# A change to a kernel

A Trainium2 kernel in Tile. Each change is traced through the code before it is run; then its result is given, and at the end why.

## The inputs

From the reference program:

~~~python
D_MODEL = 1024
BATCH = 1
SEQ = 512
DEPTH = 1
DEC_BATCH = 8
DEC_SEQ = 8
PAST_LEN = 4096
PAGE_SIZE = 128
N_HEADS = 8
QK_NOPE = 64
QK_ROPE = 32
QK_HEAD = QK_NOPE + QK_ROPE
V_HEAD = 64
Q_LORA = 384
KV_LORA = 256
ROPE_THETA = 10000.0
ATTN_SCALE = QK_HEAD ** -0.5
Q_BLOCK = 128
CONV_DIM = 512
CONV_WIDTH = 3
D_FF = int(math.ceil(8 * D_MODEL / 3 / 256)) * 256
ALPHA = (2.0 * DEPTH) ** 0.25
BETA = (8.0 * DEPTH) ** -0.25
LN_EPS = 1e-5
RMS_EPS = 1e-6
SPLITS = [Q_LORA, Q_LORA + KV_LORA, Q_LORA + KV_LORA + QK_ROPE, Q_LORA + KV_LORA + QK_ROPE + 3 * CONV_DIM]
N_IN = SPLITS[-1] + 2 * D_MODEL
kernel_name = 'hybrid_mla_shortconv_adaln_deepnorm_step'
_first_inputs = setup_inputs
_narrow_inputs = setup_inputs
~~~

The reference program's inputs, by name, type and shape:

~~~text
x_prompt: float32 [1, 512, 1024]
x_sample: float32 [8, 8, 1024]
cache_kv_latent: float32 [1, 320, 128, 256]
cache_k_rope: float32 [1, 320, 128, 32]
state_conv: float32 [1, 8, 2, 512]
page_table: int32 [8, 32]
c_prompt: float32 [1, 1024]
c_sample: float32 [8, 1024]
w_ada: float32 [1, 1024, 6144]
b_ada: float32 [1, 6144]
w_in: float32 [1, 1024, 4256]
q_norm_g: float32 [1, 384]
kv_norm_g: float32 [1, 256]
w_uq: float32 [1, 384, 768]
w_ukv: float32 [1, 256, 8, 128]
w_oa: float32 [1, 512, 1024]
conv_w: float32 [1, 3, 512]
w_oc: float32 [1, 512, 1024]
w_o: float32 [1, 1024, 1024]
ln1_g: float32 [1, 1024]
ln1_b: float32 [1, 1024]
w_ff1: float32 [1, 1024, 2816]
w_ff3: float32 [1, 1024, 2816]
w_ff2: float32 [1, 2816, 1024]
ln2_g: float32 [1, 1024]
ln2_b: float32 [1, 1024]
~~~

## The kernel

This version passes the check below. Parts that the changes do not touch are left out, as marked.

~~~python
# ... lines 1 to 3 stand in the diff
F32 = mybir.dt.float32
F32R = mybir.dt.float32r
I32 = mybir.dt.int32
AF = mybir.ActivationFunctionType
ALU = mybir.AluOpType
AX = mybir.AxisListType
PSUM = bass.MemoryType.PSUM
D = 1024
SEQ = 512
NB = 8
NT = 8
NS = NB * NT
T = SEQ + NS
HT = T // 2
PB = SEQ - HT
HEADS = 8
QL = 384
KVL = 256
CD = 512
DFF = 2816
KFF = DFF // 128
PAST = 4096
PAGE = 128
# ... lines 27 to 32 stand in the diff
LN_EPS = 1e-5
RMS_EPS = 1e-6
NEG = -1e30
MULT, ADD, SUB, MAX = ALU.mult, ALU.add, ALU.subtract, ALU.max
V_BADA, V_QG, V_KVG, V_CW, V_L1G, V_L1B, V_L2G, V_L2B, NV = 0, 48, 51, 53, 65, 73, 81, 89, 97
def build(tc, a):
    nc = tc.nc
    n_pool = a["page"].shape[0]
    mm = nc.tensor.matmul
    dma = nc.sync.dma_start
# ... lines 43 to 46 left out
    def tt(out, in0, in1, op, eng=None):
        (eng or v).tensor_tensor(out=out, in0=in0, in1=in1, op=op)
    def split(src, hi, lo, eng=None):
        act(hi, src)
        tt(lo, src, hi.bitcast(F32), SUB, eng)
    pools = []
    def pool(name, **kw):
        p = tc.tile_pool(name=name, bufs=1, reuse_waits="tile", **kw)
        t = p.__enter__()
        pools.append((p, t))
        return t
    def close(t):
        p, u = pools.pop([x[1] for x in pools].index(t))
        p.__exit__(None, None, None)
# ... lines 61 to 64 left out
        return psp.tile([128, 512], F32, tag="sc", bufs=3, name="sc")
    def ps_pv():
        return psp.tile([128, 512], F32, tag="pv", bufs=2, name="pv")
    base = pool("base")
    ident = base.tile([128, 128], F32, name="ident")
# ... lines 70 to 83 stand in the diff
            else:
                hi, lo = (wp[0].tile([128, step], F32R, tag=x, bufs=wp[1], name=x)[:, :m] for x in ("wh", "wl"))
            split(raw[:, :m], hi, lo, eng)
            out.append((hi, lo))
        return out
    def mm3(ps, wh, wl, xh, xl, start, stop):
        mm(ps, lhsT=wl, rhs=xh, start=start, stop=False)
        mm(ps, lhsT=wh, rhs=xl, start=False, stop=False)
        mm(ps, lhsT=wh, rhs=xh, start=False, stop=stop)
# ... lines 93 to 95 left out
    def gpart(pss, piece, xss, c0, ks, n):
        for ps, xs in zip(pss, xss):
            for i, k in enumerate(ks):
                c = slice(c0 + 128 * i, c0 + 128 * i + 128)
                mm3(ps[:, :HT], piece[0][:, c], piece[1][:, c], *xs[k], k == 0, k == n - 1)
    def gemm(pss, w, xss, k0=0):
        per, n = w[0][0].shape[1] // 128, len(xss[0])
        for q in range(0, n, per):
            gpart(pss, w[(k0 + q) // per], xss, (k0 + q) % per * 128, range(q, min(q + per, n)), n)
    def halves(t):
        return [(t[:, 0, k], t[:, 1, k]) for k in range(t.shape[2])]
    def bc8(ap):
        return ap.unsqueeze(2).to_broadcast([128, NB, NT])
    def s88(ap):
        return ap.rearrange("p (b t) -> p b t", t=NT)
    def rsqrt(p, vv, out):
        s = p.tile([128, HT], F32, tag="rs", bufs=1, name="rs")
        r = p.tile([128, HT], F32, tag="rr", bufs=1, name="rr")
        for f in (lambda: nc.scalar.preload_act_table_set("natural_log_exp_and_others"),
                  lambda: nc.scalar.activation(out=s, in_=vv, func=AF.Ln),
                  lambda: nc.scalar.activation(out=r, in_=s, func=AF.Exp, scale=-0.5)):
            tc.keep_in_program_order(f())
        tt(s, r, r, MULT)
        tt(s, s, vv, MULT)
        v.tensor_scalar(out=s, in0=s, scalar1=-0.5, scalar2=1.5, op0=MULT, op1=ADD)
        tt(out, r, s, MULT)
    def rms(p, ps, out, n):
        vv = p.tile([128, HT], F32, tag="rv", bufs=1, name="rv")
        v.tensor_scalar(out=vv, in0=ps, scalar1=D / n, scalar2=RMS_EPS, op0=MULT, op1=ADD)
        rsqrt(p, vv, out)
    OT = pool("ot", side="right")
    oTh = OT.tile([128, 4, T], F32R, name="oTh")
    oTl = OT.tile([128, 4, T], F32R, name="oTl")
    YP = pool("y", side="right")
    ytile = YP.tile([128, 2, 4, T], F32R, tag="y", bufs=1, name="yt")
    keep = pool("keep")
    qs2 = keep.tile([128, 2, HEADS, NS], F32, name="qs2")
    qsn, qsr = qs2[:, 0], qs2[:, 1]
    krn = keep.tile([128, NS], F32R, name="krn")
# ... lines 135 to 147 stand in the diff
        acc = (ps or ps_acc)()
        for k in range(8):
            wa = p.tile([128, 1024], F32, tag="wa", bufs=bufs, name="wa")
            dma(out=wa, in_=a["w_ada"][u, k])
            for j in range(4):
                mm(acc[32 * j:32 * j + 32, :256], lhsT=sil[:, k], rhs=wa[:, 256 * j:256 * j + 256],
                   start=k == 0, stop=k == 7)
            yield
        act(adas, acc[:, :256])
        pt = (ps or ps_sc)()
        for q in range(2):
            nc.tensor.transpose(pt[:, 128 * q:128 * q + 128], adas[:, 128 * q:128 * q + 128], ident)
        bb = vec[:, V_BADA + 8 * u:V_BADA + 8 * u + 8].rearrange("p (j q) -> p j q", q=2)
        aa = ada[:, u].rearrange("p (j q) r -> p j q r", q=2)
        for q in range(2):
            tt(aa[:, :, q], pt[:, 128 * q:128 * q + 128].rearrange("p (j r) -> p j r", r=32)[:, :, 0:9],
               bb[:, :, q].unsqueeze(2).to_broadcast([128, 4, 9]), ADD)
        if u in (0, 1):
            v.tensor_scalar(out=ada[:, u, 4:8], in0=ada[:, u, 4:8], scalar1=1.0, scalar2=None, op0=ADD)
        if u == 4:
            v.tensor_scalar(out=ada[:, u], in0=ada[:, u], scalar1=1.0, scalar2=None, op0=ADD)
        yield
    x = XP.tile([128, 8, T], F32, name="x")
    HA, HB = htile(), htile()
    hs = (halves(HA), halves(HB))
    first = [[ps_acc(), ps_acc()], [ps_acc(), ps_sc()], [ps_sc(), ps_sc()]]
    for u in range(2):
        for i, _ in enumerate(ada_mm(u, XP, 6, ps_pv)):
            if u == 0 and i == 6:
                dma(out=vec, in_=a["vec"])
                dma(out=ident, in_=a["ident"])
                v.memset(ones, 1.0 / D)
            if i in (6, 7):
                k0 = 4 * u + 2 * (i - 6)
                dma(out=x[:, k0:k0 + 2], in_=a["xT"][:, k0:k0 + 2])
        w1 = [wload(a["w_in"][m][:, 512 * u:512 * u + 512], 512)[0] for m in range(3)]
        for k in range(4 * u, 4 * u + 4):
            sh, sc = ada[:, u, k % 4], ada[:, u, 4 + k % 4]
            hf = XP.tile([128, T], F32, tag="hf", bufs=2, name="hf")
            v.tensor_scalar(out=hf[:, :SEQ], in0=x[:, k, :SEQ], scalar1=sc[:, 0:1], scalar2=sh[:, 0:1],
                            op0=MULT, op1=ADD)
            tt(s88(hf[:, SEQ:]), s88(x[:, k, SEQ:]), bc8(sc[:, 1:9]), MULT, g)
            tt(s88(hf[:, SEQ:]), s88(hf[:, SEQ:]), bc8(sh[:, 1:9]), ADD, g)
            for t, lo in ((HA, 0), (HB, HT)):
                split(hf[:, lo:lo + HT], t[:, 0, k], t[:, 1, k])
# ... lines 193 to 206 stand in the diff
    A2a = pool("a2a")
    kvf = A2a.tile([128, 2, T], F32, name="kvf")
    rst = A2a.tile([128, T], F32, name="rst")
    krt = A2a.tile([128, T], F32, name="krt")
    kra = A2a.tile([128, T], F32, name="kra")
    krb = A2a.tile([128, T], F32, name="krb")
    krh = A2a.tile([128, T], F32R, name="krh")
    krl = A2a.tile([128, T], F32R, name="krl")
    MT = {"kv": (0, 2), "kr": (2, 1), "q": (3, 3), "conv": (6, 12), "gc": (18, 8), "ga": (26, 8)}
    def win(i):
        return wload(a["w_in"][i])
    def dense(w, fn):
        pss = [ps_acc(), ps_acc()]
        gemm(pss, w, hs)
        for h_ in range(2):
            fn(pss[h_][:, :HT], h_, slice(h_ * HT, h_ * HT + HT))
    sls = [slice(0, HT), slice(HT, T)]
    sq = [A2a.tile([128, T], F32, name=f"sq{i}") for i in range(2)]
    for c in range(2):
        for ps, sl in zip(first[c], sls):
            act(kvf[:, c, sl], ps[:, :HT])
            act(sq[c][:, sl], ps[:, :HT], AF.Square)
    for h_ in range(2):
        sl = slice(h_ * HT, h_ * HT + HT)
        tt(sq[0][:, sl], sq[0][:, sl], sq[1][:, sl], ADD)
        ps = ps_sc()
        mm(ps[:, :HT], lhsT=ones, rhs=sq[0][:, sl], start=True, stop=True)
# ... lines 234 to 237 left out
        dma(out=a["lat"][c], in_=kvf[:, c])
        split(kvf[:, c], ckh[:, c], ckl[:, c])
    dma(out=krt, in_=a["krtab"])
    dma(out=nm, in_=a["nm"])
    for ps, sl in zip(first[2], sls):
# ... lines 243 to 246 left out
    dma(out=a["krope"], in_=kra[0:32])
# ... lines 248 to 255 left out
    dma(out=qtab, in_=a["qtab"])
    qf3 = [A2a.tile([128, T], F32, tag="qf3", bufs=2, name="qf3") for c in range(3)]
    qsum = A2a.tile([128, T], F32, name="qsum")
    for c in range(3):
        qg = vec[:, V_QG + c:V_QG + c + 1]
        def ev(ps, h_, sl, c=c, qg=qg):
            s = qsum if c == 0 else sq[1]
            act(s[:, sl], ps, AF.Square)
            if c:
                tt(qsum[:, sl], qsum[:, sl], sq[1][:, sl], ADD, g)
            act(qf3[c][:, sl], ps, AF.Copy, scale=qg)
        dense(win(3 + c), ev)
        split(qf3[c], qlh[:, c], qll[:, c])
    for h_ in range(2):
        sl = slice(h_ * HT, h_ * HT + HT)
        ps = ps_sc()
        mm(ps[:, :HT], lhsT=ones, rhs=qsum[:, sl], start=True, stop=True)
        rms(A2a, ps[:, :HT], rst[:, sl], QL)
        for o in range(2):
            tt(qtab[:, o, sl], qtab[:, o, sl], rst[:, sl], MULT)
    wv = wload(a["w_uv"])
    for tb in range(4):
        ps = ps_sc()
        ts = slice(128 * tb, 128 * tb + 128)
        for c in range(2):
            mm(ps, lhsT=ckl[:, c, ts], rhs=wv[c][0], start=c == 0, stop=False)
            mm(ps, lhsT=ckh[:, c, ts], rhs=wv[c][1], start=False, stop=False)
            mm(ps, lhsT=ckh[:, c, ts], rhs=wv[c][0], start=False, stop=c == 1)
        act(vt[:, tb], ps)
    ps = ps_sc()
    for c in range(2):
# ... lines 287 to 293 stand in the diff
    close(A2a)
    dma(out=st, in_=a["state"])
    def conv_unit(i):
        c0 = MT["conv"][0] + 3 * i
        cs = CV.tile([128, T], F32, tag="cs", bufs=1, name="cs")
        up = CV.tile([128, 594], F32, tag="up", bufs=1, name="up")
        cy = CV.tile([128, 594], F32, tag="cy", bufs=1, name="cy")
        upS = up[:, 514:].rearrange("p (b t) -> p b t", t=NT + 2)
        cyS = cy[:, 514:].rearrange("p (b t) -> p b t", t=NT + 2)
        dense(win(c0), lambda ps, h_, sl: act(cs[:, sl], ps))
        yield 1
        g.memset(up[:, 0:2], 0.0)
        g.tensor_copy(out=upS[:, :, 0:2], in_=st[:, i])
        def ev(ps, h_, sl):
            if h_ == 0:
                tt(up[:, 2:2 + HT], ps, cs[:, sl], MULT)
            else:
                tt(up[:, 2 + HT:514], ps[:, :PB], cs[:, HT:SEQ], MULT)
                tt(upS[:, :, 2:], s88(ps[:, PB:]), s88(cs[:, SEQ:]), MULT)
        dense(win(c0 + 1), ev)
        g.tensor_copy(out=co[:, i, 0:2], in_=up[:, 512:514])
        g.tensor_copy(out=co[:, i, 2:18].rearrange("p (b t) -> p b t", t=2), in_=upS[:, :, NT:])
        wc = [vec[:, V_CW + 3 * i + k:V_CW + 3 * i + k + 1] for k in range(3)]
        v.tensor_scalar(out=cy[:, :592], in0=up[:, 0:592], scalar1=wc[0], scalar2=None, op0=MULT)
        for k in (1, 2):
            v.scalar_tensor_tensor(out=cy[:, :592], in0=up[:, k:592 + k], scalar=wc[k], in1=cy[:, :592],
                                   op0=MULT, op1=ADD)
        yield 1
        yf = cs
        def ev(ps, h_, sl):
            if h_ == 0:
                tt(yf[:, sl], ps, cy[:, sl], MULT)
            else:
                tt(yf[:, HT:SEQ], ps[:, :PB], cy[:, HT:SEQ], MULT)
                tt(s88(yf[:, SEQ:]), s88(ps[:, PB:]), cyS[:, :, :NT], MULT)
        dense(win(c0 + 2), ev)
        split(yf, ytile[:, 0, i], ytile[:, 1, i])
        if i == 3:
            dma(out=a["conv"], in_=co)
        yield 1
    def fill_conv():
        for i in range(4):
            yield from conv_unit(i)
    gates = {}
    def fill_gates():
        gc = gates["gc"]
        for j in range(8):
            dense(win(MT["gc"][0] + j), lambda ps, h_, sl: act(gc[:, j, sl], ps))
            yield 1
        act(gc, gc, AF.Sigmoid)
        for j2 in range(4):
            w = wload(a["w_oc"][j2])
            for jj in range(2):
                j = 2 * j2 + jj
                pss = [ps_acc(), ps_acc()]
                gemm(pss, w, [[(ytile[:, 0, k, sl], ytile[:, 1, k, sl]) for k in range(4)] for sl in sls], 4 * jj)
                for ps, sl in zip(pss, sls):
                    tt(gc[:, j, sl], gc[:, j, sl], ps[:, :HT], MULT)
            yield 1
        ga = gates["ga"] = YP.tile([128, 8, T], F32, tag="y", bufs=1, name="ga")
        for j in range(8):
            dense(win(MT["ga"][0] + j), lambda ps, h_, sl: act(ga[:, j, sl], ps))
            yield 1
        act(ga, ga, AF.Sigmoid)
        yield 1
# ... lines 359 to 381 stand in the diff
        act(qsr[r2, h], qf[r2, SEQ:])
        return qhl
    offs = [0, 128, 384, 768]
    def prompt_units():
        for pr in range(4):
            ps = ps_sc()
            for c in range(2):
                ws = slice(128 * pr, 128 * pr + 128)
                mm3(ps, wukh[:, c, ws], wukl[:, c, ws], ckh[:, c, :SEQ], ckl[:, c, :SEQ], c == 0, c == 1)
            for o in range(2):
                r = slice(64 * o, 64 * o + 64)
                split(ps[r], kts[o][r, 0], kts[o][r, 1])
            Ss = []
            for o in range(2):
                q = q_unit(2 * pr + o)
                kt = kts[o]
                yield 1
                S = A2b.tile([128, 1280], F32, tag="S", bufs=2, name="S")
                Ss.append(S)
                sm = A2b.tile([128, 4, 4], F32, tag="sm", bufs=2, name="sm")
                for i in range(4):
                    n = 128 * (i + 1)
                    ps = ps_sc()
                    qs = slice(128 * i, 128 * i + 128)
                    mm3(ps[:, :n], q[:, 0, qs], q[:, 1, qs], kt[:, 0, :n], kt[:, 1, :n], True, True)
                    v.tensor_tensor_reduce(out=S[:, offs[i]:offs[i] + n], in0=ps[:, :n], in1=mask[:, SEQ - n:],
                                           scale=1.0, scalar=-3e38, op0=ADD, op1=MAX, accum_out=sm[:, 0, i:i + 1])
                v.tensor_scalar(out=sm[:, 1], in0=sm[:, 0], scalar1=-SCALE, scalar2=None, op0=MULT)
                for i in range(4):
                    sl = slice(offs[i], offs[i] + 128 * (i + 1))
                    act(S[:, sl], S[:, sl], AF.Exp, bias=sm[:, 1, i:i + 1], scale=SCALE, accum_out=sm[:, 2, i:i + 1])
                v.reciprocal(out=sm[:, 3], in_=sm[:, 2])
                for i in range(4):
                    sl = slice(offs[i], offs[i] + 128 * (i + 1))
                    v.tensor_scalar(out=S[:, sl], in0=S[:, sl], scalar1=sm[:, 3, i:i + 1], scalar2=None, op0=MULT)
                yield 1
            po = ps_pv()
            for kb in range(4):
                n = SEQ - 128 * kb
                pts = []
                for o in range(2):
                    pt = ps_sc()
                    for i in range(kb, 4):
                        nc.tensor.transpose(pt[:, 128 * (i - kb):128 * (i - kb) + 128],
                                            Ss[o][:, offs[i] + 128 * kb:offs[i] + 128 * kb + 128], ident)
                    pts.append(A2b.tile([128, SEQ], F32, tag="pt", bufs=4, name="pt"))
                    act(pts[o][:, :n], pt[:, :n])
                for o in range(2):
                    h = 2 * pr + o
                    mm(po[64 * o:64 * o + 64, 128 * kb:], lhsT=vt[:, kb, 64 * h:64 * h + 64], rhs=pts[o][:, :n],
# ... lines 432 to 456 stand in the diff
            split(qsn, qsh, qsl)
            qf_ = qr.rearrange("p i a e q -> p (i a) e q")
            zero = sel[:, :NS].unsqueeze(1).to_broadcast([128, 8, NS])
            act(qf_[64:128, :, 0], zero[64:128], scale=0.0)
            act(qf_[0:64, :, 1], zero[0:64], scale=0.0)
            ps = ps_sc()
            mm(ps, lhsT=sel, rhs=qsr, start=True, stop=True)
            for e in range(2):
                src = ps[64 * e:64 * e + 64].rearrange("p (h a e t) -> p e a h t", a=4, e=2, t=NT)[:, e]
                d = qr[64 * e:64 * e + 64].rearrange("p i a e (h t) -> p i e a h t", t=NT)[:, :, e]
                act(d[:, 0], src)
                tt(d[:, 1], src, d[:, 0].bitcast(F32), SUB)
            for c in range(2):
                ps = ps_sc()
                for k in range(4):
                    (wh, wl), w0 = wk[k // 2], 256 * (k % 2) + 128 * c
                    hh = slice(2 * k, 2 * k + 2)
                    mm3(ps[:, 128 * k:128 * k + 128], wh[:, w0:w0 + 128], wl[:, w0:w0 + 128], qsh[:, hh], qsl[:, hh],
# ... lines 475 to 501 stand in the diff
            n = NS if new else GK
            if new:
                smt[pa] = A3.tile([128, 8, NG + 1], F32, tag="sm", bufs=2, name="sm")
                kx = krn
            else:
                krh = A3.tile([128, GK], F32R, tag="krh", bufs=1, name="krh")
                kx = A3.tile([128, GK], F32R, tag="krx", bufs=2, name="krx")
                act(krh, pages["kr"])
                v.scalar_tensor_tensor(out=kx, in0=krh.bitcast(F32), scalar=nm, in1=pages["kr"], op0=MULT, op1=ADD)
            for c in range(2):
                for e in range(2):
                    rhs = cns[:, c] if new else pages[e][:, :, 128 * c:128 * c + 128]
                    mm(ps[rows(e), :n], lhsT=qa[:, c, 2 * pa + e], rhs=rhs, start=c == 0, stop=False)
            for i in (1, 0):
                mm(ps[:, :n], lhsT=qr[:, i, pa].rearrange("p e q -> p (e q)"), rhs=kx, start=False, stop=i == 0)
            return ps
        def values(pa, gg, ps, pages):
            sm = smt[pa]
            mx, gm, nb, ls, ll, cx = [sm[:, i] for i in range(6)]
            g0, g1 = slice(gg, gg + 1), slice(gg + 1, gg + 2)
            new = gg < 0
            k, np_, nj = (NS, NS, 1) if new else (GK, 128, GP)
            S = A3.tile([128, GK], F32, tag="S", bufs=2, name="S")
            if new:
                v.tensor_tensor_reduce(out=S[:, :NS], in0=ps[:, :NS], in1=smask[:, pa], scale=1.0, scalar=-3e38,
                                       op0=ADD, op1=MAX, accum_out=mx[:, g1])
            else:
                v.reduce_max(out=gm[:, g1], in_=ps, axis=AX.X)
                tt(mx[:, g1], mx[:, g0], gm[:, g1], MAX)
            v.tensor_scalar(out=nb[:, g1], in0=mx[:, g1], scalar1=-SCALE, scalar2=None, op0=MULT)
            act(S[:, :k], (S if new else ps)[:, :k], AF.Exp, bias=nb[:, g1], scale=SCALE,
                accum_out=(ll if new else ls)[:, g1])
            pt = ps_sc()
            for j in range(nj):
                nc.tensor.transpose(pt[:np_, 128 * j:128 * j + 128], S[:, np_ * j:np_ * j + np_], ident)
            pT = A3.tile([128, GP, 2, NS], F32, tag="pT", bufs=2, name="pT")
            src = pt[:np_, :128 * nj].rearrange("p (j e q) -> p j e q", j=nj, e=2)
            act(pT[:np_, :nj], src)
            pv = ps_pv()
            for j in range(nj):
                for e in range(2):
                    rhs = cn if new else pages[e][:, j, 256:]
                    mm(pv[rows(e), :KVL], lhsT=pT[:np_, j, e], rhs=rhs, start=j == 0, stop=j == nj - 1)
            if new:
                acct[pa] = A3.tile([128, KVL], F32, tag="acc", bufs=2, name="acc")
                act(acct[pa], pv[:, :KVL])
                return
            act(cx[:, g1], mx[:, g0], AF.Exp, bias=nb[:, g1], scale=SCALE)
            v.scalar_tensor_tensor(out=ll[:, g1], in0=ll[:, g0], scalar=cx[:, g1], in1=ls[:, g1], op0=MULT, op1=ADD)
            acc = acct[pa]
            v.scalar_tensor_tensor(out=acc, in0=acc, scalar=cx[:, g1], in1=pv[:, :KVL], op0=MULT, op1=ADD)
            if gg < NG - 1:
                return
            v.reciprocal(out=sm[:, 7, 0:1], in_=ll[:, NG:NG + 1])
            v.tensor_scalar(out=acc, in0=acc, scalar1=sm[:, 7, 0:1], scalar2=None, op0=MULT)
            pt = ps_sc()
            for c in range(2):
                nc.tensor.transpose(pt[:, 128 * c:128 * c + 128], acc[:, 128 * c:128 * c + 128], ident)
# ... lines 560 to 578 stand in the diff
                ws = slice(128 * pr, 128 * pr + 128)
                hh = slice(8 * c + 2 * pr, 8 * c + 2 * pr + 2)
                mm3(ps[:, 128 * pr:128 * pr + 128], wv[c][0][:, ws], wv[c][1][:, ws], olh[:, hh], oll[:, hh], c == 0, c == 1)
        src = ps.rearrange("p (a e q) -> p e a q", a=4, e=2)
# ... lines 583 to 596 stand in the diff
    def woa(j, eng=None):
        return wload(a["w_oa"][j // 2][:, 512 * (j % 2):512 * (j % 2) + 512], 512, eng=eng)
# ... lines 599 to 606 stand in the diff
            for _ in range(3):
                next(ad, None)
# ... lines 609 to 638 stand in the diff
    xr = XB.tile([128, 8, T], F32, name="xr")
    rst1 = XB.tile([128, T], F32, name="rst1")
    l1 = XB.tile([128, 2, 8], F32, name="l1")
    WO = pool("wo")
    LN = pool("ln")
    for k in range(0, 8, 2):
        dma(out=xr[:, k:k + 2], in_=a["xT"][:, k:k + 2])
        act(xr[:, k:k + 2], xr[:, k:k + 2], AF.Copy, scale=ALPHA)
    def residual(ps, j, h_, gate):
        sl = slice(h_ * HT, h_ * HT + HT)
        if h_ == 0:
            v.scalar_tensor_tensor(out=xr[:, j, sl], in0=ps, scalar=gate[:, 0:1], in1=xr[:, j, sl], op0=MULT, op1=ADD)
        else:
            v.scalar_tensor_tensor(out=xr[:, j, HT:SEQ], in0=ps[:, :PB], scalar=gate[:, 0:1], in1=xr[:, j, HT:SEQ],
                                   op0=MULT, op1=ADD)
            sg = LN.tile([128, NS], F32, tag="sg", bufs=1, name="sg")
            tt(s88(sg), s88(ps[:, PB:]), bc8(gate[:, 1:9]), MULT)
            tt(xr[:, j, SEQ:], xr[:, j, SEQ:], sg, ADD)
    class Norm:
        def __init__(self, h_, j0):
            self.sl = slice(h_ * HT, h_ * HT + HT)
            self.h_, self.j0 = h_, j0
            self.d = [xr[:, j, self.sl] for j in range(8)]
        def scratch(self, tag, bufs=1):
            return LN.tile([128, HT], F32, tag=tag, bufs=bufs, name=tag)
        def rows(self, product, gate):
            d, j0 = self.d, self.j0
            ssum = self.scratch("ssum")
            for j in range(j0):
                residual(product(j), j, self.h_, gate[:, j])
                if j:
                    tt(ssum, ssum if j > 1 else d[0], d[j], ADD, g if j < j0 - 1 else v)
            ps = ps_sc()
            mm(ps[:, :HT], lhsT=ones, rhs=ssum, start=True, stop=True)
            mu = self.scratch("mu")
            act(mu, ps[:, :HT], AF.Copy, scale=8.0 / j0)
            for j in (*range(j0, 8), *range(j0)):
                tt(d[j], d[j], mu, SUB, g if j in (1, 3) else v)
            qs = self.scratch("qs")
            act(qs, d[0], AF.Square)
            for j in (2, 1, 4, 3, 5)[:j0 - 1]:
                sq_ = self.scratch("sq", 2)
                act(sq_, d[j], AF.Square)
                tt(qs, qs, sq_, ADD, g if j == 1 else v)
            p1, p2 = ps_sc(), ps_sc()
            for j in range(j0, 8):
                residual(product(j), j, self.h_, gate[:, j])
                sq_ = self.scratch("sq", 2)
                act(sq_, d[j], AF.Square)
                mm(p1[:, :HT], lhsT=ones, rhs=d[j], start=j == j0, stop=j == 7)
                if j == 7:
                    mm(p2[:, :HT], lhsT=ones, rhs=qs, start=True, stop=False)
                    mm(p2[:, :HT], lhsT=ones, rhs=sq_, start=False, stop=True)
                else:
                    tt(qs, qs, sq_, ADD, g)
            self.p1, self.p2 = p1, p2
        def finish(self, rst, fn, first=None):
            dl, d2, vv = [self.scratch(t) for t in ("dl", "mu", "ssum")]
            act(d2, self.p1[:, :HT], AF.Square)
            act(dl, self.p1[:, :HT])
            v.scalar_tensor_tensor(out=vv, in0=self.p2[:, :HT], scalar=LN_EPS, in1=d2, op0=ADD, op1=SUB)
# ... lines 700 to 706 left out
    act(l1, vec[:, V_L1G:V_L1G + 16].rearrange("p (i j) -> p i j", i=2), AF.Copy, scale=ALPHA)
    gs = LN.tile([128, 8, 9], F32, tag="gs", bufs=1, name="gs")
    bs = LN.tile([128, 8, 9], F32, tag="bs", bufs=1, name="bs")
    def bc9(c):
        return vec[:, c:c + 8].unsqueeze(2).to_broadcast([128, 8, 9])
# ... lines 712 to 723 stand in the diff
        H2 = htile()
        n = Norm(h_, 5)
        n.rows(product, ada[:, 2])
        if h_ == 0:
# ... lines 728 to 738 stand in the diff
        rst = rst1[:, n.sl]
        def mod(j, sl, d, h_=h_, H2=H2, rst=rst):
            hf = LN.tile([128, HT], F32, tag="mf", bufs=2, name="hf2")
            m = PB if h_ else HT
            f, hi, lo = hf[:, :m], H2[:, 0, j, :m], H2[:, 1, j, :m]
            v.scalar_tensor_tensor(out=f, in0=d[:, :m], scalar=gs[:, j, 0:1], in1=rst[:, :m], op0=MULT, op1=MULT)
            act(hi, f, AF.Identity, bias=bs[:, j, 0:1])
            v.scalar_tensor_tensor(out=lo, in0=f, scalar=bs[:, j, 0:1], in1=hi.bitcast(F32), op0=ADD, op1=SUB)
        def samples(rst=rst, H2=H2):
            f = LN.tile([128, 8, NS], F32, tag="mfs", bufs=1, name="mfs")
            f4 = f.rearrange("p j (b t) -> p j b t", t=NT)
            tt(f, xr[:, :, SEQ:], rst[:, PB:].unsqueeze(1).to_broadcast([128, 8, NS]), MULT)
            for c, op in ((gs, MULT), (bs, ADD)):
                tt(f4, f4, c[:, :, 1:9].unsqueeze(3).to_broadcast([128, 8, NB, NT]), op)
            split(f, H2[:, 0, :, PB:], H2[:, 1, :, PB:])
        n.finish(rst, mod, samples if h_ else None)
        h2.append(halves(H2))
    close(LN)
    close(WO)
    LN = L2
    FP = pool("f")
    lent = place[NG2 - 8:]
    place = place[:-8] + [FP.tile([128, T], F32R, name=f"f{i}") for i in range(2 * KFF - NG2)] + lent
    fhl = [(place[2 * j], place[2 * j + 1]) for j in range(KFF)]
    def ff(j, h_, w1, w3):
        sl = slice(h_ * HT, h_ * HT + HT)
        p1 = ps_acc()
        gemm([p1], w1, [h2[h_]])
        p3 = ps_sc()
        gemm([p3], w3, [h2[h_]])
        s = LN.tile([128, HT], F32, tag="mf", bufs=3, name="s")
# ... lines 770 to 772 left out
    def wlent(src):
        out = []
        raw = wp[0].tile([128, 1024], F32, tag="wr", bufs=2, name="wr")
        dma(out=raw, in_=src)
# ... lines 777 to 796 left out
        def tile(self, shape, dt, tag, bufs, name):
            i = self.n.get(tag, 0)
            self.n[tag] = i + 1
            k = self.names.index(tag + str(i % bufs) if bufs > 1 else tag)
            return lnt[:, k // 8, k % 8, :shape[1]]
    LN = Scratch()
    for h_ in range(2):
        sl = slice(h_ * HT, h_ * HT + HT)
        def product(j, sl=sl):
            ps = ps_acc()
            for k0 in (0, 8, 16):
                kn = min(8, KFF - k0)
                (wh, wl), = wload(a["w_ff2"][j][:, k0 * 128:(k0 + kn) * 128], kn * 128)
                for k in range(kn):
                    c = slice(k * 128, k * 128 + 128)
                    f = fhl[k0 + k]
                    mm3(ps[:, :HT], wh[:, c], wl[:, c], f[0][:, sl], f[1][:, sl], k0 + k == 0, k0 + k == KFF - 1)
            return ps[:, :HT]
# ... lines 815 to 824 left out
def rope_consts():
# ... lines 826 to 832 left out
    qtab = np.stack([np.concatenate([one, cos, sin], 0), np.concatenate([cos, sin, one], 0)], 1)
# ... lines 834 to 843 left out
def pack(i):
# ... lines 845 to 854 left out
    r["w_ada"] = np.stack([wa[:, o].reshape(8, 128, 1024) for o in order])
    w = i["w_in"][0]
    o = np.cumsum([0, QL, KVL, 32, CD, CD, CD, D, D])
# ... lines 858 to 860 left out
    for n in range(4):
        for t in (wc, wvc, wb):
            conv.append(t[:, 128 * n:128 * n + 128])
    r["w_in"] = mtiles(np.concatenate([wkv, sw, sw, wkr, wkr, wq] + conv + [wgc, wga], 1))
    wu = i["w_uq"][0].reshape(QL, HEADS, 96)
    hs = []
    for h in range(HEADS):
        n, rp = wu[:, h, :64], wu[:, h, 64:]
        s = np.concatenate([rp[:, 16:], rp[:, :16]], 1)
        hs.append(np.concatenate([n, rp, s] if h % 2 == 0 else [rp, s, n], 1))
    r["w_uq"] = mtiles(np.concatenate(hs, 1))
    wk, wv = i["w_ukv"][0][..., :64], i["w_ukv"][0][..., 64:]
    r["w_uk"] = wk.reshape(2, 128, 512).transpose(1, 0, 2)
    r["w_uv"] = wv.reshape(2, 128, 512).transpose(1, 0, 2).reshape(128, 1024)
    r["w_ukT"] = wk.reshape(KVL, 4, 2, 64).transpose(2, 3, 1, 0).reshape(128, 1024)
    r["w_oa"], r["w_oc"] = pairs(mtiles(i["w_oa"][0])), pairs(mtiles(i["w_oc"][0]))
    r["w_o"] = mtiles(i["w_o"][0])
    r["w_ff1"], r["w_ff3"], r["w_ff2"] = mtiles(i["w_ff1"][0]), mtiles(i["w_ff3"][0]), mtiles(i["w_ff2"][0])
    r["vec"] = np.concatenate(
        [cols(ba[o]) for o in order] + [cols(i["q_norm_g"][0]), cols(i["kv_norm_g"][0])]
        + [i["conv_w"][0].reshape(3, 4, 128).transpose(2, 1, 0).reshape(128, 12)]
        + [cols(i[n][0]) for n in ("ln1_g", "ln1_b", "ln2_g", "ln2_b")], 1)
    r["state"] = i["state_conv"][0].reshape(NB, 2, 4, 128).transpose(3, 2, 0, 1)
    ck = i["cache_kv_latent"][0]
    ct = ck.reshape(-1, PAGE, 2, 128).transpose(0, 3, 2, 1).reshape(-1, 128, 256)
# ... lines 886 to 892 stand in the diff
    p = np.arange(128)
    r["sel"] = (p[:, None] % 32 == p[None, :] % 32).astype(np.float32)
    r["nm"] = np.where(p % 64 < 32, 0.0, -1.0).astype(np.float32)[:, None]
    r["qtab"], r["krtab"] = rope_consts()
    m = np.zeros((128, SEQ), np.float32)
    m[:, SEQ - 128:][p[None, :] > p[:, None]] = NEG
    r["mask"] = m
    kb, kt_ = np.divmod(np.arange(NS), NT)
    sm = np.full((128, 4, NS), NEG, np.float32)
    for pa in range(4):
        ok = (kb[None, :] == 2 * pa + p[:, None] // 64) & (kt_[None, :] <= p[:, None] % NT)
        sm[:, pa][ok] = 0.0
    r["smask"] = sm
    return {k: np.ascontiguousarray(x) for k, x in r.items()}
OUTS = {"y": (128, 8, T), "lat": (2, 128, T), "krope": (32, T), "conv": (128, 4, 18)}
def unpack(o):
    y = o["y"].transpose(2, 1, 0).reshape(T, D)
    lat = o["lat"].reshape(KVL, T).T
    kr = o["krope"].T
    cv = o["conv"].transpose(2, 1, 0).reshape(18, CD)
    arr = np.ascontiguousarray
    return (arr(y[:SEQ].reshape(1, SEQ, D)), arr(y[SEQ:].reshape(NB, NT, D)),
            arr(lat[:SEQ].reshape(1, 1, SEQ, KVL)), arr(kr[:SEQ].reshape(1, 1, SEQ, 32)),
            arr(cv[:2].reshape(1, 1, 2, CD)),
            arr(lat[SEQ:].reshape(1, NB, NT, KVL)), arr(kr[SEQ:].reshape(1, NB, NT, 32)),
            arr(cv[2:].reshape(1, NB, 2, CD)))
def kernel(**inputs):
    import concourse.bacc as bacc
    import concourse.tile as tile
    from concourse.bass_utils import run_bass_kernel_spmd as run
# ... lines 923 to 933 left out
~~~

## The check

Each version is built for the chip and then run in the instruction-level simulator with its race detector on. The run must end, and the outputs must be finite and agree with the reference within bounds. A version can fail by a data race, a semaphore race, a deadlock, NaN or inf, wrong values, a read of memory that it has not written, or a refusal by the build. The simulator fills memory that was never written with NaN and refuses most reads of bytes that still belong to an earlier tile. Tile gives a tile its slot at its first write; tiles of one tag take their slots in the order in which the code first writes them, while other ready work may be reordered; a deadlock over slots is found when the kernel is built.

## Change 1, to the kernel above

~~~diff
--- before.py
+++ after.py
@@ -1,3 +1,4 @@
+import itertools
 import numpy as np
 import concourse.bass as bass
 from concourse import mybir
@@ -27,6 +28,7 @@
 NPAGES = PAST // PAGE
 GP = 4
 NG = NPAGES // GP
+NRAW, AHEAD, NG2 = 7, 3, 12
 GK = GP * PAGE
 ALPHA = 2.0 ** 0.25
 SCALE = 96.0 ** -0.5
@@ -70,14 +72,14 @@
     ones = base.tile([128, 128], F32, name="ones")
     vec = base.tile([128, NV], F32, name="vec")
     ada = base.tile([128, 6, 8, 9], F32, name="ada")
-    wp = [pool("w", side="right"), 3, 512]
+    wp = [pool("w", side="right"), 3, 512, 3]
     def wload(src, n=1024, hl=None, tag="", to=None, eng=None):
         out, step = [], wp[2]
         if hl:
             to = [hl[0].tile([128, 1024], F32R, tag=x + tag, bufs=hl[1], name=x) for x in ("wh", "wl")]
         for c in range(0, n, step):
             m = min(step, n - c)
-            raw = wp[0].tile([128, step], F32, tag="wr", bufs=2, name="wr")
+            raw = wp[0].tile([128, step], F32, tag="wr", bufs=wp[3], name="wr")
             dma(out=raw[:, :m], in_=src[:, c:c + m])
             if to:
                 hi, lo = (t[:, c:c + m] for t in to)
@@ -135,13 +137,21 @@
     cn = keep.tile([NS, KVL], F32, name="cn")
     cns = keep.tile([128, 2, NS], F32, name="cns")
     nm = keep.tile([128, 1], F32, name="nm")
+    ptab = keep.tile([4 * NG, 2 * GP], I32, name="ptab")
+    idx = keep.tile([128, 4 * NPAGES], I32, name="idx")
+    lane = keep.tile([128, 1], I32, name="lane")
     CV = pool("conv", side="right")
     st = CV.tile([128, 4, NB, 2], F32, name="st")
     co = CV.tile([128, 4, 18], F32, name="co")
     sil = CV.tile([128, 8, 32], F32, name="sil")
-    csb = CV.tile([128, 8, 32], F32, name="csb")
     adas = CV.tile([128, 256], F32, name="adas")
     XP = pool("x")
+    dma(out=idx, in_=a["pages_b"])
+    dma(out=lane, in_=a["lane"])
+    dma(out=ptab, in_=a["pages"])
+    v.tensor_scalar(out=idx, in0=idx, scalar1=32, scalar2=None, op0=MULT)
+    tt(idx, idx, lane.to_broadcast([128, 4 * NPAGES]), ADD)
+    csb = XP.tile([128, 8, 32], F32, name="csb")
     dma(out=csb, in_=a["cT_vec"])
     act(sil, csb, AF.Silu)
     def ada_mm(u, p, bufs, ps=None):
@@ -193,14 +203,15 @@
         for m in range(3):
             gpart(first[m], w1[m], hs, 0, range(4 * u, 4 * u + 4), 8)
     close(XP)
+    E = pool("e", side="right")
+    qtab = E.tile([128, 2, T], F32, name="qtab")
+    ckh = E.tile([128, 2, T], F32R, name="ckh")
+    ckl = E.tile([128, 2, T], F32R, name="ckl")
+    qlh = E.tile([128, 3, T], F32R, name="qlh")
+    qll = E.tile([128, 3, T], F32R, name="qll")
+    wukh = E.tile([128, 2, 512], F32R, name="wukh")
+    wukl = E.tile([128, 2, 512], F32R, name="wukl")
     A2 = pool("a2")
-    qtab = A2.tile([128, 2, T], F32, name="qtab")
-    ckh = A2.tile([128, 2, T], F32R, name="ckh")
-    ckl = A2.tile([128, 2, T], F32R, name="ckl")
-    qlh = A2.tile([128, 3, T], F32R, name="qlh")
-    qll = A2.tile([128, 3, T], F32R, name="qll")
-    wukh = A2.tile([128, 2, 512], F32R, name="wukh")
-    wukl = A2.tile([128, 2, 512], F32R, name="wukl")
     mask = A2.tile([128, SEQ], F32, name="mask")
     vt = A2.tile([128, 4, HEADS * 64], F32, name="vt")
     kts = [A2.tile([128, 2, SEQ], F32R, name=f"kt{o}") for o in range(2)]
@@ -287,7 +298,7 @@
         nc.tensor.transpose(ps[:NS, 128 * c:128 * c + 128], kvf[:, c, SEQ:], ident)
     act(cn, ps[:NS, :KVL])
     for c in range(2):
-        wukr = wp[0].tile([128, 512], F32, tag="wr", bufs=2, name="wr")
+        wukr = wp[0].tile([128, 512], F32, tag="wr", bufs=wp[3], name="wr")
         dma(out=wukr, in_=a["w_uk"][:, c])
         split(wukr, wukh[:, c], wukl[:, c])
     dma(out=mask, in_=a["mask"])
@@ -359,23 +370,24 @@
     def fill_ada():
         for u in range(2, 6):
             yield from ada_mm(u, CV, 2)
+    E2 = pool("e2", side="right")
     A2b = pool("a2b")
     g.memset(qsn, 0.0)
     g.memset(qsr, 0.0)
     def q_unit(h):
         o = h % 2
-        raw = A2b.tile([128, QL], F32, tag="wqr", bufs=2, name="wqr")
-        hi = A2b.tile([128, QL], F32R, tag="wqh", bufs=2, name="wqh")
-        lo = A2b.tile([128, QL], F32R, tag="wql", bufs=2, name="wql")
+        raw = E2.tile([128, QL], F32, tag="wqr", bufs=2, name="wqr")
+        hi = E2.tile([128, QL], F32R, tag="wqh", bufs=2, name="wqh")
+        lo = E2.tile([128, QL], F32R, tag="wql", bufs=2, name="wql")
         dma(out=raw, in_=a["w_uq"][h])
         split(raw, hi, lo)
-        qf = A2b.tile([128, T], F32, tag="qf", bufs=1, name="qf")
+        qf = E2.tile([128, T], F32, tag="qf", bufs=1, name="qf")
         for h_ in range(2):
             sl = slice(h_ * HT, h_ * HT + HT)
             ps = ps_sc()
             gemm([ps], [(hi, lo)], [[(qlh[:, k, sl], qll[:, k, sl]) for k in range(3)]])
             tt(qf[:, sl], ps[:, :HT], qtab[:, o, sl], MULT)
-        qhl = A2b.tile([128, 2, SEQ], F32R, tag="qhl", bufs=2, name="qhl")
+        qhl = E2.tile([128, 2, SEQ], F32R, tag="qhl", bufs=2, name="qhl")
         split(qf[:, :SEQ], qhl[:, 0], qhl[:, 1])
         r, r2 = slice(64 * o, 64 * o + 64), slice(64 - 64 * o, 128 - 64 * o)
         act(qsn[r, h], qf[r, SEQ:])
@@ -432,25 +444,37 @@
                        start=kb == 0, stop=kb == 3)
             split(po, oTh[:, pr, :SEQ], oTl[:, pr, :SEQ])
             yield 1
-    def sample_units(A3):
-        raws = [A3.tile([128, GP, 512], F32, tag="raw", bufs=NRAW, name="raw") for _ in range(2)]
+    ring = {"raw": (0, NRAW, 6), "kr": (0, 3, 2)}
+    def ring_tile(name, shape, dt=F32):
+        i, n, early = ring[name]
+        ring[name] = ((i + 1) % n, n, early)
+        return (RP if i < early else gates["a3"]).tile(shape, dt, tag=f"{name}{i}", bufs=1, name=name)
+    def load(pa, gg):
+        pages = {}
+        if gg < 0:
+            return pages
+        i = pa * NG + gg
+        _, vs = nc.values_load_multi_w_load_instructions(
+            ptab[i:i + 1, :], engines=[mybir.EngineType.SP], min_val=0, max_val=n_pool - 1,
+            skip_runtime_bounds_check_because="a page table holds indices of the pool")
+        for e in range(2):
+            raw = pages[e] = ring_tile("raw", [128, GP, 512])
+            for j in range(GP):
+                dma(out=raw[:, j], in_=a["page"][bass.ds(vs[GP * e + j], 1)].rearrange("a p d -> p (a d)"))
+        kr = pages["kr"] = ring_tile("kr", [128, GK])
+        for j in range(GP):
+            i = pa * NPAGES + GP * gg + j
+            g.indirect_dma_start(kr[:, 128 * j:128 * j + 128], None, a["krT"],
+                                 bass.IndirectOffsetOnAxis(ap=idx[:, i:i + 1], axis=0))
+        return pages
+    def sample_units(A3, pages):
         qa = A3.tile([128, 2, NB, NS], F32, name="qa")
         qr = A3.tile([128, 2, 4, 2, NS], F32R, name="qr")
         qsh = A3.tile([128, HEADS, NS], F32R, tag="S", bufs=2, name="qsh")
         qsl = A3.tile([128, HEADS, NS], F32R, tag="S", bufs=2, name="qsl")
         sel = A3.tile([128, 128], F32, name="sel")
         smask = A3.tile([128, 4, NS], F32, name="smask")
-        ptab = A3.tile([1, 4 * NG * 2 * GP], I32, name="ptab")
-        idx = A3.tile([128, 4 * NPAGES], I32, name="idx")
-        lane = A3.tile([128, 1], I32, name="lane")
-        dma(out=idx, in_=a["pages_b"])
-        dma(out=lane, in_=a["lane"])
-        dma(out=ptab, in_=a["pages"])
-        v.tensor_scalar(out=idx, in0=idx, scalar1=32, scalar2=None, op0=MULT)
-        tt(idx, idx, lane.to_broadcast([128, 4 * NPAGES]), ADD)
-        units = [(pa, gg) for pa in range(4) for gg in range(-1, NG)]
         def prepare():
-            pages.extend(load(*u) for u in units[:AHEAD])
             dma(out=sel, in_=a["sel"])
             dma(out=smask, in_=a["smask"])
             wk = wload(a["w_ukT"])
@@ -475,27 +499,8 @@
                         True, True)
                 act(qa[:, c].rearrange("p b (h t) -> p h b t", t=NT), ps.rearrange("p (h b t) -> p h b t", h=HEADS, t=NT))
             yield
-        pages = []
         def rows(e):
             return slice(64 * e, 64 * e + 64)
-        def load(pa, gg):
-            pages = {}
-            if gg < 0:
-                return pages
-            i = (pa * NG + gg) * 2 * GP
-            _, vs = nc.values_load_multi_w_load_instructions(
-                ptab[0:1, i:i + 2 * GP], engines=[mybir.EngineType.SP], min_val=0, max_val=n_pool - 1,
-                skip_runtime_bounds_check_because="a page table holds indices of the pool")
-            for e in range(2):
-                raw = pages[e] = raws.pop(0) if raws else A3.tile([128, GP, 512], F32, tag="raw", bufs=NRAW, name="raw")
-                for j in range(GP):
-                    dma(out=raw[:, j], in_=a["page"][bass.ds(vs[GP * e + j], 1)].rearrange("a p d -> p (a d)"))
-            kr = pages["kr"] = A3.tile([128, GK], F32, tag="kr", bufs=3, name="kr")
-            for j in range(GP):
-                i = pa * NPAGES + GP * gg + j
-                g.indirect_dma_start(kr[:, 128 * j:128 * j + 128], None, a["krT"],
-                                     bass.IndirectOffsetOnAxis(ap=idx[:, i:i + 1], axis=0))
-            return pages
         def scores(pa, gg, pages):
             ps = ps_sc()
             new = gg < 0
@@ -560,19 +565,26 @@
             for c in range(2):
                 act(qs2[:, c].rearrange("p h (a e t) -> p a e h t", a=4, e=2)[:, pa],
                     pt[:, 128 * c:128 * c + 128].rearrange("p (e h t) -> p e h t", e=2, t=NT))
+        def latent(ol2, p0, p1):
+            c = slice(2 * NT * p0, 2 * NT * p1)
+            for i in range(2):
+                split(qs2[:, i, :, c], ol2[:, 0, i, :, c], ol2[:, 1, i, :, c])
         smt, acct = {}, {}
         yield from prepare()
         nxt = scores(*units[0], pages[0])
         for i, u in enumerate(units):
-            if i + AHEAD < len(units):
+            if len(pages) <= i + AHEAD < len(units):
                 pages.append(load(*units[i + AHEAD]))
+            if i == len(units) - 1:
+                ol2 = ring_tile("raw", [128, 2, 2, HEADS, NS], F32R)
+                wv2 = ring_tile("raw", [128, 2, 1024], F32R)
+                wv = wload(a["w_uv"], to=(wv2[:, 0], wv2[:, 1]))
+                latent(ol2, 0, 3)
             cur, nxt = nxt, scores(*units[i + 1], pages[i + 1]) if i + 1 < len(units) else None
             values(*u, cur, pages[i])
             yield 1
-        ol2 = A3.tile([128, 2, 2 * HEADS, NS], F32R, tag="raw", bufs=NRAW, name="ol2")
-        olh, oll = ol2[:, 0], ol2[:, 1]
-        split(qs2.rearrange("p c h q -> p (c h) q"), olh, oll)
-        wv = wload(a["w_uv"])
+        latent(ol2, 3, 4)
+        olh, oll = (ol2[:, i].rearrange("p c h q -> p (c h) q") for i in range(2))
         ps = ps_sc()
         for pr in range(4):
             for c in range(2):
@@ -583,14 +595,12 @@
         for e in range(2):
             split(src[rows(e), e], oTh[rows(e), :, SEQ:], oTl[rows(e), :, SEQ:])
         yield
-    NRAW, AHEAD = 7, 2
-    NG2 = 12
-    M = []
-    def to_m(j, h_, w, p):
+    M, wo = [], []
+    def to_m(j, h_, w, p, bufs=2):
         sl = slice(h_ * HT, h_ * HT + HT)
         ps = ps_acc()
         gemm([ps], w, [[(oTh[:, k, sl], oTl[:, k, sl]) for k in range(4)]])
-        mf = p.tile([128, HT], F32, tag="mf", bufs=2, name="mf")
+        mf = p.tile([128, HT], F32, tag="mf", bufs=bufs, name="mf")
         tt(mf, gates["ga"][:, j, sl], ps[:, :HT], MULT)
         tt(mf, mf, gates["gc"][:, j, sl], ADD)
         split(mf, M[h_][:, 0, j], M[h_][:, 1, j])
@@ -599,8 +609,9 @@
     def fill_oa():
         M.append(htile())
         for j in range(8):
-            to_m(j, 0, woa(j), gates["a3"])
+            to_m(j, 0, woa(j), gates["a3"], 1)
             yield 0.25
+        wo.append(wload(a["w_o"][0]))
     def fill_ca():
         ad = fill_ada()
         for _ in fill_conv():
@@ -609,30 +620,37 @@
             yield 1
         for _ in ad:
             pass
-    def fillers():
-        yield from fill_ca()
-        close(CV)
-        gates["pool"] = pool("gc", side="right")
-        gates["gc"] = gates["pool"].tile([128, 8, T], F32, name="gct")
-        yield from fill_gates()
-        yield from fill_oa()
     def merge(s, f, nf, ns):
-        done = 0
-        for i, _ in enumerate(s):
-            while done * ns < (i + 1) * nf:
+        done, i = 0, 0
+        while i < ns and next(s, None) is not None:
+            i += 1
+            while done * ns < i * nf:
                 u = next(f, None)
                 if u is None:
                     break
                 done += u
-    F = fillers()
-    merge(prompt_units(), F, 14, 20)
-    close(A2b)
-    close(A2)
-    A3 = gates["a3"] = pool("a3")
+    S, F = prompt_units(), fill_ca()
+    merge(S, F, 12, 18)
+    for _ in F:
+        pass
+    close(E2)
+    close(E)
+    close(CV)
+    gates["pool"] = pool("gc", side="right")
+    gates["gc"] = gates["pool"].tile([128, 8, T], F32, name="gct")
+    RP = pool("raw", side="right")
+    F = itertools.chain(fill_gates(), fill_oa())
+    units = [(pa, gg) for pa in range(4) for gg in range(-1, NG)]
     with tc.manual_schedule(engines={mybir.EngineType.SP}):
-        merge(sample_units(A3), F, 21, 37)
+        pages = [load(*u) for u in units[:3]]
+        merge(S, F, 3, 3)
+        close(A2b)
+        close(A2)
+        A3 = gates["a3"] = pool("a3")
+        merge(sample_units(A3, pages), F, 20, 37)
         for _ in F:
             pass
+    close(RP)
     close(A3)
     close(keep)
     XB = pool("xb")
@@ -712,12 +730,12 @@
     tt(gs, ada[:, 4], bc9(V_L1G), MULT)
     tt(bs, ada[:, 4], bc9(V_L1B), MULT)
     tt(bs, bs, ada[:, 3], ADD)
-    wo = [wload(a["w_o"][j], hl=(WO, 8), tag="o") if j < 4 else None for j in range(8)]
+    wo += [wload(a["w_o"][j], hl=(WO, 7), tag="o") if j < 4 else None for j in range(1, 8)]
     h2 = []
     for h_ in range(2):
         def product(j, h_=h_):
             if wo[j] is None:
-                wo[j] = wload(a["w_o"][j], hl=(WO, 8), tag="o")
+                wo[j] = wload(a["w_o"][j], hl=(WO, 7), tag="o")
             ps = ps_acc()
             gemm([ps], wo[j], [halves(M[h_])])
             return ps[:, :HT]
@@ -728,11 +746,12 @@
             M.append(htile())
             for j in range(8):
                 to_m(j, 1, woa(j, g), LN)
+            wo[0] = wload(a["w_o"][0])
             close(gates["pool"])
             close(YP)
             close(OT)
             close(wp[0])
-            wp[:] = [pool("w2", side="right"), 4, 1024]
+            wp[:] = [pool("w2", side="right"), 4, 1024, 2]
             L2 = pool("ln2", side="right")
             FG = pool("g", side="right")
             place = [FG.tile([128, T], F32R, name=f"g{i}") for i in range(NG2)]
@@ -886,7 +905,7 @@
     r["page"] = np.concatenate([ct, ck], 2)
     r["krT"] = i["cache_k_rope"][0].transpose(0, 2, 1).reshape(-1, PAGE)
     pt = i["page_table"]
-    r["pages"] = pt.reshape(4, 2, NG, GP).transpose(0, 2, 1, 3).reshape(1, -1)
+    r["pages"] = pt.reshape(4, 2, NG, GP).transpose(0, 2, 1, 3).reshape(4 * NG, 2 * GP)
     r["pages_b"] = np.repeat(pt.reshape(4, 2, NPAGES).transpose(1, 0, 2).reshape(2, -1), 64, 0)
     r["lane"] = (np.arange(128, dtype=np.int32) % 32)[:, None]
     r["ident"] = np.eye(128, dtype=np.float32)
~~~

### Trace

1. Hunks in order.
 - `import itertools`; `NRAW, AHEAD, NG2 = 7, 3, 12` become module constants (AHEAD was 2).
 - `wp` gains a fourth entry, the `wr` buffer count (3; 2 after the `w2` switch).
 - `ptab` [32, 8], `idx` and `lane` move to `keep` and load early. `csb` moves to `XP`.
 - `qtab, ckh, ckl, qlh, qll, wukh, wukl` move to right-side `E`. The `q_unit` tiles move to right-side `E2`, `qhl` included.
 - `load` moves out of `sample_units`; `ring_tile` gives raw0..5 and kr0..1 to `RP`, the others to `a3`.
 - `latent` splits `qs2` in two parts; `ol2` and `wv2` take ring slots.
 - `to_m` gets `bufs`; `wo[0]` is loaded into `wp`, `WO` drops to 7.
 - `merge` is rewritten around `next(s, None) is not None`; the prompt is merged in two pieces, with closes between.
 - `pages` is packed as (32, 8).

2. `wr`. Both users in the early pool pass `bufs=wp[3]`, which is 3. After `wp[:] = [pool("w2", side="right"), 4, 1024, 2]`, `wload` passes 2, and `wlent` writes a literal 2. The counts agree.

3. Index tables. The first load is unit (0,0): i = 0, so `ptab[0:1, :]` supplies eight values. A middle one, (2,3), gives i = 19, and the last, (3,7), gives i = 31, inside 32 rows. The pack `transpose(0, 2, 1, 3).reshape(4 * NG, 2 * GP)` puts row pa*8+gg in the same order as the former flat slice. `idx` is written by DMA, multiplied by 32 and has `lane` added before any gather. `keep` closes after `A3`. The Trainium skill does not say whether a register load may start at partition 19; nothing printed objects.

4. `csb` in `XP`: its reader, `act(sil, csb, AF.Silu)`, stands right after its DMA, far before `close(XP)`. `sil` stays in `CV`, which `ada_mm` needs until `fill_ca` is drained. Closed.

5. Ring arithmetic. The three preloaded units are (0,-1), (0,0), (0,1): an empty dict, then raw0..3 and kr0..1, all below the early limits 6 and 2, so `gates["a3"]` is not needed before it exists. The 32 loads would use 64 raw draws. `ol2` would be draw 64, slot 1, last held by draw 57 (unit 32); `wv2` would be slot 2, last held by draw 58 (unit 33). At i = 35 both units would be past their values. Both shapes have 2048 words, as `[128, GP, 512]` has. Consistent, provided the loop is reached.

6. Prompt split. Each `pr` in `prompt_units` yields 2 per `o` and once at the end: 5, and 20 in all. After 18 the generator rests just after `q = q_unit(7)`. Then `close(E2)` and `close(E)` run, and the resumed code still reads `q[:, 0, qs]`, a `qhl` tile in `E2`. Is that a read of lost bytes? From the right after `y`, `CV` takes about 17.5 KiB, `E` 35840 B, and `E2` places `qhl` last, roughly at 65 to 73 KB. `gc` takes 18432 B and `RP` 53248 B, about 71.7 KB, so raw5 alone would overlap `qhl`. raw5 is drawn at i = 0 of the sample loop, after the reads of `q` in program order. Whether the builder accepts use of a tile after its pool closes is not printed; this stays an open risk, not a finding. `wo[0]`, read at h_ = 1 after `close(wp[0])`, has the same character.

7. `merge` itself. The new loop is `while i < ns and next(s, None) is not None:`. It stops on exhaustion and also on any yielded None. Which values do the generators yield? `prompt_units` yields 1 everywhere. The filler `fill_ca` yields 1; `ada_mm` has bare yields, but `fill_ca` consumes those by `next(ad, None)` and by a `for`. `fill_gates` yields 1, `fill_oa` 0.25.

8. `sample_units` does `yield from prepare()`. `prepare` ends with a bare `yield` after `act(qa[:, c]...)`, at the indent of its body, hence it hands out None. Run `merge(sample_units(A3, pages), F, 20, 37)` by hand: done = 0, i = 0. The first `next(s, None)` executes the tile creations and all of `prepare`, then returns None. `None is not None` is False, so the loop exits with i = 0. The former `for i, _ in enumerate(s)` ignored the value. So no `scores`, no `values`, no `latent`, and no final block of `sample_units` is ever traced; the last bare `yield` there is not reached.

9. Does anything resume that generator? The object is an unnamed argument of `merge`. The next lines are `for _ in F: pass`, `close(RP)`, `close(A3)`. F is drained on its own: the remaining gates, then `fill_oa`, with `gates["a3"]` set. Nothing else drives the sample branch.

10. What goes unwritten? The only printed writer of the sample columns of `oTh` and `oTl` is `split(src[rows(e), e], oTh[rows(e), :, SEQ:], oTl[rows(e), :, SEQ:])`, in the untraced tail. The prompt writes `oTh[:, pr, :SEQ]`, columns 0..511. Columns 512..575 stay unwritten.

11. Who reads them? `fill_oa` calls `to_m(j, 0, ...)`, columns 0..287: written. Later, in the h_ = 0 branch, `to_m(j, 1, woa(j, g), LN)` feeds `oTh[:, k, 288:576]` to the matmuls, so 64 moving columns are unwritten. `OT` opened early on the right and stays open until after these matmuls; only `w` precedes it there among the printed pools. Its bytes therefore belonged to no earlier tile, and the simulator's NaN fill applies.

12. Propagation. PSUM columns for the samples become NaN; `tt(mf, gates["ga"][:, j, sl], ps[:, :HT], MULT)` keeps NaN, and the split carries it into `M[1]`, then `w_o`, the residual, the norm and `y[SEQ:]`. An ordering accident cannot rescue it, as the writer does not exist on any schedule.

13. Other places, briefly. The `wo[0]` piece loaded at the end of `fill_oa` takes two of three `wh`/`wl` slots; the `to=` loads and the `hl=` loads do not take them, and it holds its slots to `product(0)` at h_ = 0. Page loads without readers are harmless: each raw is written once and released.

14. Weighing. The bare `yield` against `is not None` is certain on every schedule and leaves the sample columns of the attention output unwritten. The use after close in step 6 is only possible and rests on builder behaviour not shown. Never-written bytes appear as NaN rather than as an earlier tile's data, so the forecast is NaN, first in the h_ = 1 matmuls of `to_m`; a refusal as an unwritten read is the nearest alternative.

Verdict before the run: it produces NaN or inf (chance of passing: 3 in 100).

### Result

The version read memory that it had not written, or went out of bounds.

~~~text
RuntimeError: Attempt to read data for sbuf tensor oTh_74 (id: 10) accessed memory that's partially uninitialized
~~~

## Trying a fix

Step 8 found it: `oTh_74` is `oTh`, whose columns 512..575 lack their writer. Changing only the test falls short: `sample_units` yields 1 + 36 + 1 = 38 times, so the limit 37 drops the tail. The patch uses a sentinel and a drain.

~~~diff
--- before.py
+++ after.py
@@ -623,5 +623,5 @@
     def merge(s, f, nf, ns):
         done, i = 0, 0
-        while i < ns and next(s, None) is not None:
+        while i < ns and next(s, s) is not s:
             i += 1
             while done * ns < i * nf:
@@ -648,6 +648,7 @@
         close(A2)
         A3 = gates["a3"] = pool("a3")
-        merge(sample_units(A3, pages), F, 20, 37)
-        for _ in F:
+        S = sample_units(A3, pages)
+        merge(S, F, 20, 37)
+        for _ in itertools.chain(S, F):
             pass
     close(RP)
~~~

The generator object as sentinel lets a yielded None count, and the drain runs the last `latent` and the sample split before `RP` and `A3` close. All 32 ring loads now execute, so later `ptab` rows, slot reuse and the space of `a3` are tried in earnest. `wo[0]` after `close(wp[0])` also becomes visible. The ring arithmetic holds, so a pass is likely. Chance of passing: 80 in 100.

The patched version passed the check.

The patched version passed, though it was not run on a chip. The pass bears out the two hunks together; neither was tested alone, so the shortfall of the limit 37 rests on the count. The patch cures the fault: the sample branch is traced to its end. It keeps the whole change; the filler pieces still left in `F` are traced after the tail. No other printed place needs mending.

## Why change 1 failed

A generator does only the work that its driver asks for, and `yield from` hands every value of the inner generator to that driver. The bare `yield` of `prepare` thus reached a `merge` that took None for exhaustion. Before the change, `for i, _ in enumerate(s)` ignored the values and ran to exhaustion, so neither the None nor a count that was too low did harm.

The second rule concerns the count: code after the last productive yield runs only when one more `next` is made. There `ns` had set only the pace; the change made it a limit as well.

A chip would be harmed too: the sample attention is absent from the program, and stale SBUF contents would reach `y`.

The trace in hindsight. The cause was right, the symptom wrong: the forecast was NaN, the message is a refused read, which step 14 had named as the nearest alternative. Steps 7, 8 and 10 decided it and hold, and so does step 11 apart from the clause quoted next.

Step 11, "the simulator's NaN fill applies", and step 14, "Never-written bytes appear as NaN", did not come about: the read itself was refused, so step 12's propagation was not reached. Step 8 missed that `37` stops the generator before its tail even when no None ends the loop.

Recounted and right: 20 prompt yields, 64 draws, slots 1 and 2, 35840 and 53248 bytes. Step 6's doubt about `q` after `close(E2)`, and the one about `wo[0]`, rested on unseen builder behaviour. The patched version leaves both alone and passed, and it also runs the register loads at the later rows of `ptab` that step 3 doubted.

To carry over. When a `for` over a generator is replaced by calls of `next`, check that no yield can hand out the value that stands for exhaustion (a bare `yield` hands out None). If a count limits the calls, count those needed to run the code after the last productive yield.
